# A change to a kernel

A Trainium2 kernel in raw Bass. Each change is traced through the code before it is run; then its result is given, and at the end why.

## The inputs

From the reference program:

~~~python
D_MODEL = 2048
BATCH = 1
SEQ = 256
DEPTH = 1
MLA_HEADS = 8
QK_NOPE = 128
QK_ROPE = 64
V_HEAD = 128
Q_LORA = 512
KV_LORA = 512
ROPE_THETA = 10000.0
SWA_Q_HEADS = 16
SWA_KV_HEADS = 2
SWA_GROUP = SWA_Q_HEADS // SWA_KV_HEADS
SWA_HEAD_DIM = 64
WINDOW = 128
BLOCK = 128
REL_BUCKETS = 32
REL_MAX_DIST = 128
MLP_HIDDEN = 4 * D_MODEL
EPS = 1e-6
MLA_WIDTH = MLA_HEADS * V_HEAD
SWA_WIDTH = SWA_Q_HEADS * SWA_HEAD_DIM
MIX_WIDTH = MLA_WIDTH + SWA_WIDTH
SWA_KV_WIDTH = SWA_KV_HEADS * SWA_HEAD_DIM
IN_WIDTH = Q_LORA + KV_LORA + QK_ROPE + SWA_WIDTH + 2 * SWA_KV_WIDTH
IN_SPLIT_POINTS = (
    Q_LORA,
    Q_LORA + KV_LORA,
    Q_LORA + KV_LORA + QK_ROPE,
    Q_LORA + KV_LORA + QK_ROPE + SWA_WIDTH,
    Q_LORA + KV_LORA + QK_ROPE + SWA_WIDTH + SWA_KV_WIDTH,
)
SGU_WIDTH = D_MODEL // 2
SGU_CHUNK = 128
SGU_GROUPS = 8
SGU_GROUP_DIM = SGU_WIDTH // SGU_GROUPS
HY_WIDTH = D_MODEL // 2
HY_ORDER = 2
HY_SHORT = 3
HY_EMB = 33
HY_BANDS = (HY_EMB - 1) // 2
def setup_inputs(seed=0):
    out = dict(first_inputs(seed))
    for name, value in second_inputs(seed + 1).items():
        if name != "x":
            out[name + "_2"] = value
    return out
def setup_inputs(seed=0):
    import zlib
    import numpy as np
    out = dict(_drawn_inputs(seed))
    spreads = {}
    factors = {'attn_norm': 3.325,
     'q_a_norm': 8.0,
     'kv_a_norm': 6.016,
     'sinks': 8.0,
     'b_ada_2': 8.0,
     'b_in_2': 8.0,
     'sgu_ln_g_2': 192.368,
     'sgu_ln_b_2': 200.0,
     'sgu_b_2': 200.0,
     'hy_conv_w_2': 2.876,
     'hy_conv_b_2': 8.0,
     'hy_w1_2': 7.767,
     'hy_b1_2': 8.0,
     'hy_w2_2': 6.526,
     'hy_b2_2': 8.0,
     'hy_freq_2': 8.0,
     'hy_w3_2': 5.813,
     'hy_skip_2': 2.994,
     'w_branch_b_2': 2.927,
     'b_o_2': 200.0,
     'ln1_b_2': 2.831,
     'b_m1_2': 8.0,
     'b_m2_2': 8.0,
     'ln2_b_2': 2.749,
     'sgu_w_2': 3.071}
    for name, (base, spread) in spreads.items():
        noise = np.random.default_rng([zlib.crc32(name.encode()), seed]).standard_normal(out[name].shape)
        drawn = base * np.exp(spread * noise) if base else spread * noise
        out[name] = __import__('jax').numpy.asarray(drawn.astype(out[name].dtype))
    for name, factor in factors.items():
        out[name] = (out[name] * factor).astype(out[name].dtype)
    return out
~~~

## The kernel

This version passes the check below. Parts that the changes do not touch are left out, as marked.

~~~python
import math
from contextlib import ExitStack
import concourse.bass as bass
import numpy as np
from concourse import mybir
F32 = mybir.dt.float32
F32R = mybir.dt.float32r
I32 = mybir.dt.int32
BF16 = mybir.dt.bfloat16
ALU = mybir.AluOpType
ACT = mybir.ActivationFunctionType
AX = mybir.AxisListType
P = 128
D = 2048
S = 256
NB = S // P
DC = D // P
Q_LORA = 512
KV_LORA = 512
# ... lines 20 to 23 left out
SWH = 16
# ... lines 25 to 29 left out
SGUC = 8
HYC = 24
# ... lines 32 to 35 left out
TILE = 2048
RING = 4
T_IN, T_QB, T_KVB, T_WOUT = 0, 20, 23, 27
T_MLP1 = 43
T_Z = 171
T_BA, T_BB, T_WO, T_MLP2 = 243, 251, 259, 275
# ... lines 42 to 45 left out
U_BA, U_BB, U_WO, U_MLP2 = 132, 140, 148, 156
QT, QU = 32, 16
N_ADA = 96
ADA_Q = 12
# ... lines 50 to 63 left out
    for t0, t1, u0, steps in (
        (T_IN, T_QB, U_IN, 16), (T_QB, T_WOUT, U_QB, 4), (T_WOUT, T_BA, U_WOUT, 16),
        (T_BA, T_WO, U_BA, 8), (T_WO, N_TILES, U_WO, 16),
    ):
# ... lines 68 to 93 left out
def _program(nc, dram, out, ctx):
    names = {}
    def sem(name):
        if name not in names:
            names[name] = ctx.enter_context(nc.semaphore(name))
        return names[name]
    A0 = -(-nc.sbuf_base // 64) * 64
    ctx.enter_context(nc.sbuf_tensor("arena", [P, 53200], F32))
    def at(name, shape, dt, off):
        return nc.alloc_sbuf_tensor_at(name, shape, dt, offset=A0 + off)
    K = 1024
    stage = at("stage", [P, RING, TILE], F32, 0)
    w_hi = at("w_hi", [P, 2, TILE], F32R, 32 * K)
    w_lo = at("w_lo", [P, 2, TILE], F32R, 48 * K)
    xs = at("xs", [P, DC, 2 * S], F32R, 64 * K)
    resid = at("resid", [P, DC, S], F32, 96 * K)
    H = 112 * K
    hs = at("hs", [P, DC, 2 * S], F32R, H)
    Z = 144 * K
# ... lines 113 to 117 left out
    mod = at("mod", [P, 96], F32, o + 1024)
    fold = at("fold", [P, DC], F32, o + 1408)
    mask = at("mask", [P, 3 * P], F32, o + 1504)
    g2b = at("g2b", [P, DC], F32, o + 3040)
# ... lines 122 to 128 stand in the diff
    c_raw = at("c_raw", [P, 2 * LC, S], F32, H + 16 * K)
    steps = at("steps", [P, 16, P], BF16, H + 24 * K)
    v_tok = at("v_tok", [P, NB, NH * P], F32, H + 24 * K)
    bias = at("bias", [P, SWH, 3 * P], F32, Z)
# ... lines 133 to 139 left out
    v_swa = at("v_swa", [P, S], F32, Z + 33 * K)
# ... lines 141 to 143 left out
    tev = at("tev", [P, 2, 2, S], F32, Z + 50 * K)
    r_x = at("r_x", [P, S], F32, Z + 38 * K)
    r_q = at("r_q", [P, S], F32, Z + 39 * K)
    r_kv = at("r_kv", [P, S], F32, Z + 40 * K)
# ... lines 148 to 165 left out
    gate_b = at("gate_b", [P, DC, S], F32, Z)
    z_h = at("z_h", [P, HYC, S], F32, Z + 16 * K)
    z_u = at("z_u", [P, SGUC, S], F32, Z + 16 * K)
    z_v = at("z_v", [P, SGUC, S], F32, Z + 24 * K)
# ... lines 170 to 173 left out
    mixacc = at("mixacc", [P, DC, S], F32, H)
# ... lines 175 to 197 left out
    ps = ctx.enter_context(nc.psum_tensor("ps", [P, 8, 512], F32))
    def prob_of(b):
        return prob_a if b % 2 == 0 else prob_b if b < NPAIR else prob_c
    def col(name, i=0, n=1, parts=P):
        return cols[0:parts, bass.ds(i + COLS[name], n)]
    def f(ap):
        return ap.bitcast(F32)
# ... lines 205 to 217 stand in the diff
        ws = dram["wstream"]
        sp.dma_start(cols[:], dram["cols"]).then_inc(sem("cols_loaded"), 16)
        def load(n, slot, q=0):
            sp.dma_start(stage[:, slot, :], ws[n]).then_inc(loaded[slot], 16)
        for g in range(4):
            sp.dma_start(resid[:, 4 * g:4 * g + 4], dram["xT"][:, 4 * g:4 * g + 4]).then_inc(sem(f"x_loaded_{g}"), 16)
# ... lines 224 to 259 left out
    def _(pool):
# ... lines 261 to 278 left out
        def load_w3(i):
            n, half = divmod(i, 2)
            for d in range(2):
                a = (d * 2 + n) * 1024 + half * 512
                pool.dma_start(w3[:, d, :], dram["w3"][:, a:a + 512]).then_inc(sem("w3_loaded"), 16)
        load_w3(0)
        pool.wait_ge(tile_done, T_BA)
# ... lines 286 to 290 left out
        for i in range(1, 4):
            pool.wait_ge(sem("filters_made"), i)
            load_w3(i)
    @blk.tensor
    def _(pe):
        def gemm_tile(u, rhs, k0, nj, first, last, wpar, upar, off, ready):
            if first and not (isinstance(u, int) and u < 2):
                pe.wait_ge(psum_free, u - 1)
            for j in range(nj):
                if ready is not None and j % 4 == 0:
# ... lines 301 to 320 stand in the diff
            if T_WOUT <= w < T_WOUT + 4:
                starts = not ends
            else:
                starts = nu == 2 or nj == 8 and (first_unit(w - 1)[0] != u if w else True)
            uu = u if q is None else u + QU * q
            pe.wait_ge(lo_ready, (w if q is None else w + QT * q) + 1)
            for i in range(nu):
                k0 = 0 if starts else 8
                if i:
                    mm.then_inc(sem("half_done"), 1)
                mm = gemm_tile(uu + i, rhs, k0, nj, starts, ends, w % 2, (u + i) % 2, i * 1024, ready)
            mm.then_inc(tile_done, 1)
        def stats(src, n, first, last, bank=4):
            for i in range(n):
                mm = pe.matmul(ps[:, bank, 0:S], ones[:], src[:, i, :], start=(first and i == 0),
                               stop=(last and i == n - 1))
            return mm
# ... lines 338 to 343 left out
        def mix_made(g):
            return evac_done, U_BB + 2 * (g + 1)
        def swa_scores(b):
            for h in range(2):
                a = slice(64 * h, 64 * h + 64)
                for c0, qb, kb in ((0, 0, 0), (P, 1, 0), (2 * P, 1, 1)):
                    mm = pe.matmul(ps[:, 4 + h, c0:c0 + P], q_swa[a, b, qb * P:qb * P + P],
                                   k_swa[a, kb * P:kb * P + P], start=True, stop=True)
            return mm
        def mla_scores(b):
            for h in range(2):
# ... lines 355 to 357 left out
                for c0, qb, n in ((0, 0, P), (P, 1, S)):
                    o2 = ps[:, 4 + h, c0:c0 + n]
# ... lines 360 to 362 left out
                    mm = pe.matmul(o2, q_rope[a, 2 * s + 1, qc], k_rope[a, 1, 0:n], start=False, stop=True)
            return mm
        def turn_probs(b):
            prob = prob_of(b)
            for h in range(2):
                for j in range(3):
                    i = 3 * h + j
                    mm = pe.transpose(ps[:, 6 + i // 4, (i % 4) * P:(i % 4) * P + P], prob[:, h, j * P:j * P + P],
                                      ident[:])
            return mm
        def swa_values(b):
            for h in range(2):
                a = slice(64 * h, 64 * h + 64)
                o2 = ps[64 * h:64 * h + 64, 6, :]
                pe.matmul(o2[:, 0:P], vs_tok[:, 0, a], prob_t[:, 3 * h, :], start=True, stop=True)
                pe.matmul(o2[:, P:S], vs_tok[:, 0, a], prob_t[:, 3 * h + 1, :], start=True, stop=False)
                mm = pe.matmul(o2[:, P:S], vs_tok[:, 1, a], prob_t[:, 3 * h + 2, :], start=False, stop=True)
            return mm
        def mla_values(b):
            for h in range(2):
                hd = 2 * b + h
                a = slice(hd * P, hd * P + P)
                o2 = ps[:, 6 + h, :]
                pe.matmul(o2[:, 0:P], v_tok[:, 0, a], prob_t[:, 3 * h, :], start=True, stop=True)
                pe.matmul(o2[:, P:S], v_tok[:, 0, a], prob_t[:, 3 * h + 1, :], start=True, stop=False)
                mm = pe.matmul(o2[:, P:S], v_tok[:, 1, a], prob_t[:, 3 * h + 2, :], start=False, stop=True)
# ... lines 389 to 483 left out
        def quarter(q, t0, u0, made, sums=None):
# ... lines 485 to 556 left out
        def filter_spectrum(i):
# ... lines 558 to 560 left out
            for m in range(4):
                for j in range(2):
                    mm = pe.matmul(ps[:, m, :], dft[:, j, m * P:m * P + P], h_sd[:, m // 2, j, :], start=(j == 0),
                                   stop=(j == 1 and m != 2))
                if m == 2:
                    for j in range(2):
                        mm = pe.matmul(ps[:, m, :], nyq[:], h_sd[:, 0, j, :], start=False, stop=(j == 1))
            mm.then_inc(sem("spectrum_made"), 1)
        def input_spectrum(i):
            pe.wait_ge(sem("u_ready"), i + 1)
            for m in range(4):
                for j in range(2):
                    a = dft_u[:, j, :] if m == 2 else dft[:, j, m * P:m * P + P]
                    mm = pe.matmul(ps[:, 4 + m, :], a, u_tok[:, j, :], start=(j == 0), stop=(j == 1))
            mm.then_inc(sem("u_spectrum"), 1)
        def back(i):
            pe.wait_ge(sem("y_made"), i + 1)
            for c in range(4):
                for m in range(4):
                    mm = pe.matmul(ps[:, 4 + c // 2, (c % 2) * S:(c % 2) * S + S], y_spec[:, m, c * P:c * P + P],
# ... lines 581 to 621 left out
    def _(act):
        done = [0]
        def link(ins):
            ins.then_inc(sem("act_step"), 1)
            done[0] += 1
            act.wait_ge(sem("act_step"), done[0])
        def split(w, q=None, places=0):
            n = place(w)
            land = 16 * (n // RING + 1)
            act.wait_ge(loaded[n % RING], land if q is None else 16 * (places // RING) * q + land)
            if q is not None:
                act.wait_ge(tile_done, QT * q + w - 1)
# ... lines 634 to 648 stand in the diff
            act.wait_ge(sem("var_ready"), roots[0])
            act.activation(vb[:], va[:], ACT.Sqrt).then_inc(sem("root_ready"), 1)
        act.wait_ge(sem("cols_loaded"), 16)
        for g in range(4):
            act.wait_ge(sem(f"x_loaded_{g}"), 16)
            for i in range(4 * g, 4 * g + 4):
                act.activation(xs[:, i, 0:S], resid[:, i, :], ACT.Copy, scale=col("attn_norm", i)).then_inc(
# ... lines 656 to 658 left out
        for g in range(4):
            if g >= 2:
                act.wait_ge(sem("x_summed"), g - 1)
            act.activation(sq[:, g % 2], resid[:, 4 * g:4 * g + 4, :], ACT.Square).then_inc(sem("x_squared"), 1)
# ... lines 663 to 672 left out
        def take_turned(b):
# ... lines 674 to 678 left out
            act.activation(prob_t[:, 4:6], ps[:, 7, 0:2 * P].rearrange("p (a b) -> p a b", b=P), ACT.Copy).then_inc(
                sem("probs_t_ready"), 1)
        def latent(i):
            act.wait_ge(evac_done, U_IN + 8 + 2 * i)
            act.activation(sq[:, i], c_raw[:, 4 * i:4 * i + 4, :], ACT.Square).then_inc(sem("c_squared"), 1)
            for c in range(LC):
                act.activation((c_q, c_kv)[i][:, c, 0:S], c_raw[:, 4 * i + c, :], ACT.Copy,
                               scale=col(("q_a_norm", "kv_a_norm")[i], c)).then_inc(sem("c_hi"), 1)
        def swa_out(b):
            act.wait_ge(sem("values_ready"), b + 1)
            act.activation(q_swa[:, b, :], ps[:, 6, 0:S], ACT.Copy).then_inc(sem("attn_out"), 1)
        for w in range(T_IN, T_QB):
# ... lines 691 to 694 left out
                softmax_exp(b)
                act.activation(st[:, 22:26], st[:, 18:22], ACT.Exp).then_inc(sem("sink_exp"), 1)
# ... lines 697 to 704 stand in the diff
                    act.activation(t[:], t[:], ACT.Sin).then_inc(sem("angle_done"), 1)
            if 1 <= b <= NPAIR:
                swa_out(b - 1)
            if w == SWA_0 - 1:
                act.wait_ge(sem("vs_turned"), 1)
                act.activation(vs_tok[:], ps[:, 7, 0:S].rearrange("p (a b) -> p a b", b=P), ACT.Copy).then_inc(
                    sem("vs_taken"), 1)
            if w == T_QB - 3:
                latent(0)
            if w == T_QB - 1:
                root()
        latent(1)
        act.wait_ge(tile_done, T_QB)
        act.wait_ge(sem("attn_out"), NPAIR)
# ... lines 719 to 727 stand in the diff
                j = w - (MLA_0 - 3)
                act.wait_ge(sem("v_turned"), j + 1)
                act.activation(v_tok[:, :, 4 * j * P:4 * (j + 1) * P], ps[:, 6:8, :], ACT.Copy).then_inc(
                    sem("v_taken"), 1)
        def mla_out(b):
            act.wait_ge(sem("values_ready"), b + 1)
            h = NH + 2 * (b - NPAIR)
            act.activation(xs[:, h:h + 2, 0:S], ps[:, 6:8, 0:S], ACT.Copy).then_inc(sem("y_hi_ready"), 1)
        def m_square(g):
            act.wait_ge(evac_done, U_WOUT + 2 * (g + 1))
            if g >= 2:
                act.wait_ge(sem("m_summed"), g - 1)
            act.activation(sq[:, g % 2], resid[:, 4 * g:4 * g + 4, :], ACT.Square).then_inc(sem("m_squared"), 1)
        for w in range(T_WOUT, T_MLP1):
# ... lines 742 to 750 left out
            if w == T_WOUT + 2:
                for b in range(NPAIR + 2, LAST_PAIR + 1):
                    take_turned(b - 1)
                    if b < LAST_PAIR:
                        softmax_exp(b)
# ... lines 756 to 768 stand in the diff
                act.wait_ge(sem("c_loaded"), 16)
                act.activation(cond[:], c_row[:], ACT.Exp, scale=-1.0).then_inc(sem("cond_exp"), 1)
        root()
        for g in range(4):
            act.wait_ge(sem("m_scaled"), g + 1)
            for i in range(4):
                act.activation(xs[:, 4 * g + i, 0:S], nrm[:, g % 2, i, :], ACT.Copy,
                               scale=col("mlp_norm", 4 * g + i)).then_inc(sem("xs_hi"), 1)
        def f_square(g):
            act.wait_ge(evac_done, U_Z - 8 + 2 * (g + 1))
            if g >= 2:
                act.wait_ge(sem("f_summed"), g - 1)
            act.activation(sq2[:, g % 2], resid[:, 4 * g:4 * g + 4, :], ACT.Square).then_inc(sem("f_squared"), 1)
        def mlp_quarter(q, t0, u0, ups, places, squares=False):
            for l in range(QT):
# ... lines 784 to 790 stand in the diff
                if not isinstance(q, int) or t0 + l + 2 + QT * q < N_TILES:
# ... lines 792 to 799 stand in the diff
            mlp_quarter(q, T_MLP1, U_MLP1, 0, QS)
        mlp_quarter(3, T_MLP1, U_MLP1, 0, QS, True)
        root()
        for g in range(4):
            act.wait_ge(sem("nrm_ready"), g + 1)
            act.activation(xs[:, 4 * g:4 * g + 4, 0:S], nrm[:, g % 2], ACT.Copy).then_inc(sem("nrm_hi"), 1)
        for w in range(T_Z, T_BA):
            split(w + 2)
            u, nu, ends, _ = first_unit(w)
            i = u - U_Z
            if w == T_Z + 12:
                act.wait_ge(sem("v_centered"), 1)
# ... lines 812 to 829 stand in the diff
                j = (w - T_Z - 16) // 2
                act.wait_ge(sem("vn_turned"), j + 1)
                act.activation(vn_tok[:, j].rearrange("p (a b) -> p a b", a=2), ps[:, 6:8, :], ACT.Copy).then_inc(
                    sem("vn_taken"), 1)
            if w == T_Z + 27:
                act.wait_ge(sem("gated"), 1)
                act.activation(y_a[:, :, 0:S], z_v[:], ACT.Copy).then_inc(sem("ya_hi"), 1)
# ... lines 837 to 843 stand in the diff
            if w == T_BA + 3:
                act.wait_ge(sem("delta_loaded"), 16)
                for j in range(NB):
                    act.activation(win[:, :, j, :], delta[:], ACT.Exp, scale=col("negt", j)).then_inc(
                        sem("win_ready"), 1)
        def take_input(i):
# ... lines 850 to 854 left out
            act.activation(u_tok[:], ps[:, 4:6, :], ACT.Copy).then_inc(sem("u_ready"), 1)
# ... lines 856 to 866 left out
        def take_yb(half):
            act.wait_ge(sem("conv_out"), 3 + half)
            act.activation(y_b[:, 4 * half:4 * half + 4, 0:S], z_h[:, 4 * half:4 * half + 4, :],
                           ACT.Copy).then_inc(sem("yb_hi"), 1)
# ... lines 871 to 883 left out
                take_yb(i - 2)
# ... lines 885 to 891 stand in the diff
        for w in range(T_WO, T_MLP2):
# ... lines 893 to 900 stand in the diff
                act.wait_ge(sem(name + "_centered"), g + 1)
                if g >= 2:
                    act.wait_ge(sem(name + "_summed"), g - 1)
                act.activation(sq[:, g % 2], resid[:, 4 * g:4 * g + 4, :], ACT.Square).then_inc(
# ... lines 905 to 907 left out
        for g in range(4, 8):
            act.wait_ge(sem("nrm_ready"), g + 1)
            act.activation(xs[:, 4 * g - 16:4 * g - 12, 0:S], nrm[:, g % 2], ACT.Copy).then_inc(sem("nrm_hi"), 1)
        with act.Fori(0, 3) as q:
            mlp_quarter(q, T_MLP2, U_MLP2, 2 * QU, QT)
        mlp_quarter(3, T_MLP2, U_MLP2, 2 * QU, QT)
# ... lines 914 to 919 left out
    def _(dve):
        done = [0]
        def link(ins):
            ins.then_inc(sem("vec_step"), 1)
            done[0] += 1
            dve.wait_ge(sem("vec_step"), done[0])
        tt, ts, stt = dve.tensor_tensor, dve.tensor_scalar, dve.scalar_tensor_tensor
        def split(w, q=None):
            n = place(w)
            dve.wait_ge(hi_ready, w + 1 if q is None else QT * q + w + 1)
            tt(w_lo[:, w % 2, :], stage[:, n % RING, :], f(w_hi[:, w % 2, :]), ALU.subtract).then_inc(lo_ready, 1)
        def rsqrt(bank, n, eps, dst, k):
            link(ts(va[:], ps[:, bank, 0:S], 1.0 / n, eps, ALU.mult, ALU.add))
            dve.nop().then_inc(sem("var_ready"), 1)
# ... lines 934 to 937 left out
            link(ts(vc[:], vc[:], -0.5, 1.5, ALU.mult, ALU.add))
# ... lines 939 to 961 stand in the diff
                dve.wait_ge(sem(f"x_loaded_{i // 4}"), 16)
            dve.wait_ge(sem("xs_hi"), i + 1)
            ins = stt(xs[:, i, S:2 * S], resid[:, i, :], col("attn_norm", i), f(xs[:, i, 0:S]), ALU.mult,
                      ALU.subtract)
            if i % 4 == 3:
                ins.then_inc(sem("xs_ready"), 1)
# ... lines 968 to 1008 left out
        def latent(i):
            for c in range(LC):
                dve.wait_ge(sem("c_hi"), LC * i + c + 1)
                dst = (c_q, c_kv)[i]
                ins = stt(dst[:, c, S:2 * S], c_raw[:, 4 * i + c, :], col(("q_a_norm", "kv_a_norm")[i], c),
                          f(dst[:, c, 0:S]), ALU.mult, ALU.subtract)
            ins.then_inc(sem(("cq_split", "ckv_split")[i]), 1)
        def positions():
# ... lines 1017 to 1024 left out
            link(ts(ang[:], pos_f[:], col("inv"), None, ALU.mult))
# ... lines 1026 to 1028 left out
        for w in range(T_IN, T_QB):
            b = w - SWA_0
            if 0 <= b < NPAIR:
                softmax_max(b, SWA_SCALE, bias[:, 2 * b:2 * b + 2, :], True)
            if 0 <= b < NPAIR:
                softmax_norm(b, True)
            if w:
# ... lines 1036 to 1046 stand in the diff
                    elif i == 5:
# ... lines 1048 to 1054 stand in the diff
                ch = w - 2
                dve.wait_ge(sem("bias_summed"), ch + 1)
                for g in range(4):
                    a = ch * 64 + g * 16
                    ins = tt(bias[:, :, a:a + 16], ps[:, 4 + g, 0:16 * SWH].rearrange("p (k h) -> p h k", h=SWH),
                             mask[:, a:a + 16].unsqueeze(1).broadcast_to([P, SWH, 16]), ALU.add)
                ins.then_inc(sem("bias_taken"), 1)
            if 1 <= w <= 6:
                ch = w - 1
                part, half = divmod(ch, 2)
# ... lines 1065 to 1070 left out
                stt(steps[:], pq, col("thr"), pk, ALU.subtract, ALU.is_ge).then_inc(sem("steps_ready"), 1)
# ... lines 1072 to 1077 left out
        def rope(x1, x2, signal):
# ... lines 1079 to 1083 left out
            link(tt(x2, rope_tmp[:, 2, :], rope_tmp[:, 3, :], ALU.add))
            if signal is not None:
                dve.nop().then_inc(signal, 1)
        for w in range(T_QB, T_WOUT):
            u0, nu, ends, _ = first_unit(w)
# ... lines 1089 to 1095 stand in the diff
                elif i < 6:
                    dst = q_rope[:, 2 * i - 8:2 * i - 6, :]
                elif i < 10:
# ... lines 1099 to 1105 stand in the diff
                    dve.nop().then_inc(sem("c_taken"), 2)
                if i in (4, 5):
                    dve.wait_ge(evac_done, u + 1)
                    rope(dst[:, 0, :], dst[:, 1, :], sem("rope_done") if i == 5 else None)
            if w == T_QB + 1:
# ... lines 1111 to 1122 left out
        for w in range(T_WOUT, T_MLP1):
# ... lines 1124 to 1131 left out
            if w == T_WOUT + 2:
# ... lines 1133 to 1136 left out
                    mla_lo(b - 1)
            if w < T_MLP1 - 1:
# ... lines 1139 to 1147 stand in the diff
                dve.wait_ge(sem("cond_exp"), 1)
                link(ts(cond[:], cond[:], 1.0, None, ALU.add))
            if T_WOUT + 7 <= w < T_WOUT + 11:
                a = slice((w - T_WOUT - 7) * 512, (w - T_WOUT - 6) * 512)
                link(dve.reciprocal(cond[:, a], cond[:, a]))
            if w == T_WOUT + 11:
                dve.wait_ge(sem("mod_cleared"), 1)
                link(tt(cond[:], cond[:], c_row[:], ALU.mult))
        dve.wait_ge(evac_done, U_MLP1)
        dve.wait_ge(sem("m_summed"), 4)
        rsqrt(4, D, EPS, vb[:], 4)
        for g in range(5):
            if g < 4:
                if g >= 2:
                    dve.wait_ge(sem("xs_ready"), 4 + g - 1)
                tt(nrm[:, g % 2], resid[:, 4 * g:4 * g + 4, :], over(vb, 4), ALU.mult).then_inc(sem("m_scaled"), 1)
            if g:
                for i in range(4 * g - 4, 4 * g):
                    dve.wait_ge(sem("xs_hi"), DC + i + 1)
                    ins = stt(xs[:, i, S:2 * S], nrm[:, (g - 1) % 2, i % 4, :], col("mlp_norm", i),
                              f(xs[:, i, 0:S]), ALU.mult, ALU.subtract)
                ins.then_inc(sem("xs_ready"), 1)
        def condition(w, q=None):
            n = place(w) + 1
            kind, a = ORDER[n]
            if kind == "a":
                land = 16 * (n // RING + 1)
                dve.wait_ge(loaded[n % RING], land if q is None else 16 * (QS // RING) * q + land)
                src = stage[:, n % RING, :]
                dst = mod[:, a:a + 1] if q is None else mod[:, bass.ds(ADA_Q * q + a, 1)]
                stt(src, src, 1.0, cond[:], ALU.mult, ALU.mult, accum_out=dst).then_inc(ada_mac, 1)
        def mlp_quarter(q, t0, u0, ups, second):
            for l in range(QT):
                late = isinstance(q, int) and l == QT - 1
                if not late:
                    if not isinstance(q, int) or t0 + l + 2 + QT * q < N_TILES:
                        split(t0 + l + 2, q)
                    if not second:
                        condition(t0 + l + 2, q)
                if l % 2:
# ... lines 1188 to 1201 stand in the diff
                                ins = stt(resid[:, c + i, :], t[:, i, :], mod[:, 80 + c + i:81 + c + i],
# ... lines 1203 to 1209 stand in the diff
        with dve.Fori(0, 3) as q:
            mlp_quarter(q, T_MLP1, U_MLP1, 0, False)
        mlp_quarter(3, T_MLP1, U_MLP1, 0, False)
        dve.wait_ge(ada_mac, N_ADA // 2)
        link(tt(mod[:, 0:48], mod[:, 0:48], col("b_ada", 0, 48), ALU.add))
# ... lines 1215 to 1220 stand in the diff
        def modulated_lo(g, base):
            dve.wait_ge(sem("nrm_hi"), base + g + 1)
            tt(xs[:, 4 * g:4 * g + 4, S:2 * S], nrm[:, g % 2], f(xs[:, 4 * g:4 * g + 4, 0:S]),
               ALU.subtract).then_inc(sem("xs_ready"), 1)
        def modulate(g, sh, sc):
            if g >= 2:
                dve.wait_ge(sem("xs_ready"), (8 if sh == 0 else 12) + g - 1)
            for i in range(4 * g, 4 * g + 4):
                ins = ts(nrm[:, g % 2, i % 4, :], resid[:, i, :], mod[:, sc + i:sc + i + 1],
                         mod[:, sh + i:sh + i + 1], ALU.mult, ALU.add)
            ins.then_inc(sem("nrm_ready"), 1)
        for g in range(4):
            link(tt(resid[:, 4 * g:4 * g + 4, :], resid[:, 4 * g:4 * g + 4, :], over(vb, 4), ALU.mult))
# ... lines 1234 to 1237 left out
        for w in range(T_Z, T_BA):
            split(w + 2)
# ... lines 1240 to 1253 stand in the diff
                                ALU.add))
                        link(stt(z_h[:, k, 1:S], t[:, c, 0:S - 1], col("conv_w", k), z_h[:, k, 1:S], ALU.mult,
                                 ALU.add))
                        ins = stt(z_h[:, k, 0:S - 1], t[:, c, 1:S], col("conv_w", 2 * HYC + k), z_h[:, k, 0:S - 1],
                                  ALU.mult, ALU.add)
                    ins.then_inc(evac_done, 1)
            if w == T_Z + 11:
                dve.wait_ge(evac_done, U_Z + 4)
                dve.wait_ge(sem("v_meaned"), 1)
                link(ts(va[:], ps[:, 4, 0:S], 1.0 / 1024, None, ALU.mult))
                tt(z_v[:], z_v[:], over(va, SGUC), ALU.subtract).then_inc(sem("v_centered"), 1)
            if w == T_Z + 14:
# ... lines 1266 to 1268 left out
                for i in range(SGUC):
                    ins = ts(z_v[:, i, :], z_v[:, i, :], col("sgu_g", i), col("sgu_b", i), ALU.mult, ALU.add)
# ... lines 1271 to 1277 left out
            if w == T_Z + 26:
                tt(z_v[:], z_v[:], z_u[:], ALU.mult).then_inc(sem("gated"), 1)
            if w == T_Z + 29:
                dve.wait_ge(sem("ya_hi"), 1)
                tt(y_a[:, :, S:2 * S], z_v[:], f(y_a[:, :, 0:S]), ALU.subtract).then_inc(sem("sgu_done"), 1)
        dve.wait_ge(ada_mac, N_ADA)
        link(tt(mod[:, 48:96], mod[:, 48:96], col("b_ada", 48, 48), ALU.add))
        link(ts(mod[:, 64:80], mod[:, 64:80], 1.0, None, ALU.add))
        tt(g2b[:], mod[:, 80:96], col("b_m2", 0, DC), ALU.mult)
        link(tt(fold[:], mod[:, 64:80], col("ln1_b", 0, DC), ALU.mult))
        tt(mod[:, 48:64], mod[:, 48:64], fold[:], ALU.add)
        tt(mod[:, 64:80], mod[:, 64:80], col("ln1_g", 0, DC), ALU.mult)
        link(stt(g2b[:], col("ln1_b", 0, DC), ALPHA, g2b[:], ALU.mult, ALU.add))
        ts(fold[:], col("ln1_g", 0, DC), ALPHA, None, ALU.mult)
        for w in range(T_BA, T_BB):
# ... lines 1293 to 1301 stand in the diff
                link(ts(hid_b[:], ps[0:64, 4, 0:S], col(("hb1", "hb2")[i], 0, 1, 64), col("freq", 0, 1, 64), ALU.add,
                        ALU.mult))
                turn_back(hid_a[:], hid_b[:], hid_n[:], 0.0, sem("hid_arg"))
        def decay(i):
            n, half = divmod(i, 2)
# ... lines 1307 to 1310 left out
            else:
                dve.wait_ge(tile_done, T_BB)
# ... lines 1313 to 1329 left out
        def gate(i):
            n, half = divmod(i, 2)
            dve.wait_ge(sem("conv_made"), i + 1)
            for c in range(4):
                k = 4 * half + c
                ins = stt(z_h[:, k, :], z_h[:, k, :], col("skip", 8 * n + k),
# ... lines 1336 to 1357 left out
        def mix_lo(u):
            c = 2 * (u - U_BB)
            dve.wait_ge(sem("mix_hi"), u - U_BB + 1)
            tt(xs[:, c:c + 2, S:2 * S], tev[:, u % 2], f(xs[:, c:c + 2, 0:S]), ALU.subtract).then_inc(evac_done, 1)
        for w in range(T_BB, T_WO):
            split(w + 2)
# ... lines 1364 to 1372 stand in the diff
            if w < T_MLP2 - 1:
                split(w + 2)
# ... lines 1375 to 1385 stand in the diff
            for g in range(4):
                tt(resid[:, 4 * g:4 * g + 4, :], resid[:, 4 * g:4 * g + 4, :], over(va, 4),
# ... lines 1388 to 1390 left out
            for g in range(4):
                link(tt(resid[:, 4 * g:4 * g + 4, :], resid[:, 4 * g:4 * g + 4, :], over(vb, 4), ALU.mult))
                if name == "ln2":
                    for i in range(4 * g, 4 * g + 4):
                        ts(resid[:, i, :], resid[:, i, :], col("ln2_g", i), col("ln2_b", i), ALU.mult,
                           ALU.add).then_inc(sem("out_ready"), 1)
# ... lines 1397 to 1401 left out
        dve.wait_ge(evac_done, U_MLP2)
        layer_norm("ln1", 7)
        modulated_lo(3, 4)
        for i in range(DC):
            ins = ts(resid[:, i, :], resid[:, i, :], fold[:, i:i + 1], g2b[:, i:i + 1], ALU.mult, ALU.add)
# ... lines 1407 to 1424 left out
def lay_out(a):
# ... lines 1426 to 1444 left out
    first = np.concatenate([tiles_of(w_in, 10, D), tiles_of(w_qb, 6, Q_LORA), tiles_of(kvb, 8, KV_LORA),
                            wo, *mlp(a["w_up"], a["w_down"])])
    order = np.r_[D // 2:D, 0:D // 2, D // 2 * 5:D // 2 * 5 + 2 * D, D:D // 2 * 5]
    second = np.concatenate([tiles_of(a["w_in_2"][0][:, order], 36, D), tiles_of(a["w_branch_a_2"][0], 8, D // 2),
# ... lines 1449 to 1452 left out
    at = np.array([place(i) for i in range(N_TILES)])
# ... lines 1454 to 1480 left out
    before = np.where(k > q, 0.0, MASKED).astype(f32)
# ... lines 1482 to 1527 left out
~~~

## The check

Each version is built for the chip and then run in the instruction-level simulator with its race detector on. The run must end, and the outputs must be finite and agree with the reference within bounds. A version can fail by a data race, a semaphore race, a deadlock, NaN or inf, wrong values, a read of memory that it has not written, or a refusal by the build. The simulator fills memory that was never written with NaN and refuses most reads of bytes that still belong to an earlier tile.

## Change 1, to the kernel above

~~~diff
--- before.py
+++ after.py
@@ -122,7 +122,8 @@
     va = at("va", [P, S], F32, o + 3104)
     vb = at("vb", [P, S], F32, o + 4128)
     vc = at("vc", [P, S], F32, o + 5152)
-    assert o + 6176 <= 53200 * 4
+    g1b = at("g1b", [P, DC], F32, o + 6176)
+    assert o + 6240 <= 53200 * 4
     nrm = at("nrm", [P, 2, 4, S], F32, H)
     c_q = at("c_q", [P, LC, 2 * S], F32R, H)
     c_kv = at("c_kv", [P, LC, 2 * S], F32R, H + 8 * K)
@@ -205,13 +206,21 @@
     loaded = [sem(f"weights_loaded_{i}") for i in range(RING)]
     hi_ready, lo_ready = sem("hi_ready"), sem("lo_ready")
     tile_done = sem("tile_done")
-    cross_ready = sem("cross_ready")
+    relu_ready = sem("relu_ready")
     psum_free = sem("psum_free")
     evac_done = sem("evac_done")
     squared, act_hi = sem("squared"), sem("act_hi")
     ada_mac = sem("ada_mac")
     def freed(e, w):
         e.wait_ge(lo_ready, w + 1)
+    def acc(u):
+        b = 2 * (u % 2)
+        return ps[:, b:b + 2, 0:S]
+    def summed(e, u, w, q=None):
+        if T_QB <= w < T_WOUT and u % 2 == 0:
+            e.wait_ge(sem("half_done"), w - T_QB + 1)
+        else:
+            e.wait_ge(tile_done, w + 1 if q is None else QT * q + w + 1)
     blk = ctx.enter_context(nc.Block())
     @blk.sync
     def _(sp):
@@ -301,20 +310,12 @@
                     pe.wait_ge(*ready((k0 + j) // 4))
                 for c in range(2):
                     a = off + (j * 2 + c) * P
-                    o2 = ps[:, 2 * upar + c, :]
+                    o2 = ps[:, 2 * upar + c, 0:S]
                     k = k0 + j
-                    def high(stop):
-                        return pe.matmul(o2, w_hi[:, wpar, a:a + P], rhs[:, k, :], start=(first and j == 0),
-                                         stop=stop)
-                    def low():
-                        return pe.matmul(o2[:, S:2 * S], w_lo[:, wpar, a:a + P], rhs[:, k, 0:S], start=False,
-                                         stop=False)
-                    if last and j == nj - 1:
-                        low()
-                        mm = high(True)
-                    else:
-                        high(False)
-                        mm = low()
+                    hi, lo = w_hi[:, wpar, a:a + P], w_lo[:, wpar, a:a + P]
+                    pe.matmul(o2, hi, rhs[:, k, 0:S], start=(first and j == 0), stop=False)
+                    pe.matmul(o2, hi, rhs[:, k, S:2 * S], start=False, stop=False)
+                    mm = pe.matmul(o2, lo, rhs[:, k, 0:S], start=False, stop=(last and j == nj - 1))
             return mm
         def tile(w, rhs, q=None, ready=None):
             u, nu, ends, nj = first_unit(w)
@@ -634,15 +635,18 @@
             elif w >= 2:
                 act.wait_ge(tile_done, w - 1)
             act.activation(w_hi[:, w % 2, :], stage[:, n % RING, :], ACT.Copy).then_inc(hi_ready, 1)
-        def take_cross(u, w, q=None):
-            if T_QB <= w < T_WOUT and u % 2 == 0:
-                act.wait_ge(sem("half_done"), w - T_QB + 1)
+        def take_relu(u, w, q, second):
+            summed(act, u, w, q)
+            act.wait_ge(evac_done, QU * q + u - 1)
+            if second:
+                for c in range(2):
+                    ins = act.activation(tev[:, u % 2, c], acc(u)[:, c], ACT.Relu,
+                                         bias=col("b_m1", 16 * q + 2 * (u - U_MLP2) + c))
             else:
-                act.wait_ge(tile_done, w + 1 if q is None else QT * q + w + 1)
-            if q is not None or u >= 2:
-                act.wait_ge(evac_done, u - 1 if q is None else QU * q + u - 1)
-            b = 2 * (u % 2)
-            act.activation(tev[:, u % 2], ps[:, b:b + 2, S:2 * S], ACT.Copy).then_inc(cross_ready, 1)
+                ins = act.activation(tev[:, u % 2], acc(u), ACT.Relu)
+            ins.then_inc(psum_free, 1)
+            act.wait_ge(psum_free, QU * q + u + 1)
+            act.nop().then_inc(relu_ready, 1)
         roots = [0]
         def root():
             roots[0] += 1
@@ -697,8 +701,6 @@
             if w:
                 split(w + 2)
             u, nu, ends, _ = first_unit(w)
-            if ends:
-                take_cross(u, w)
             if w == 3:
                 for i, t in enumerate((sin, cos)):
                     act.wait_ge(sem("angle_ready"), i + 1)
@@ -719,9 +721,7 @@
         act.activation(xs[:, 0:NH, 0:S], q_swa[:], ACT.Copy).then_inc(sem("swa_hi"), 1)
         for w in range(T_QB, T_WOUT):
             u, nu, ends, _ = first_unit(w)
-            take_cross(u, w)
             split(w + 2)
-            take_cross(u + 1, w)
             if w == T_QB:
                 root()
             if w in (MLA_0 - 3, MLA_0 - 2):
@@ -756,13 +756,10 @@
                     mla_out(b - 1)
             u, nu, ends, _ = first_unit(w)
             if w == T_MLP1 - 1:
-                take_cross(u, w)
                 m_square(3)
                 split(w + 2)
                 continue
             split(w + 2)
-            if ends:
-                take_cross(u, w)
             if w in (T_WOUT + 4, T_WOUT + 8, T_WOUT + 12):
                 m_square((w - T_WOUT - 4) // 4)
             if w == T_WOUT + 4:
@@ -784,7 +781,6 @@
                 if squares and l in (20, 24, 28):
                     f_square((l - 20) // 4)
                 if squares and l == QT - 1:
-                    take_cross(u0 + l // 2, t0 + l, q)
                     f_square(3)
                     split(t0 + l + 2, q, places)
                     continue
@@ -792,8 +788,8 @@
                     split(t0 + l + 2, q, places)
                 if l % 2:
                     j = l // 2
-                    take_cross(u0 + j, t0 + l, q)
                     if j < QU // 2:
+                        take_relu(u0 + j, t0 + l, q, t0 == T_MLP2)
                         act.wait_ge(squared, QU // 2 * q + ups + j + 1)
                         act.activation(hs[:, 2 * j:2 * j + 2, 0:S], tev[:, j % 2], ACT.Copy).then_inc(act_hi, 1)
         with act.Fori(0, 3) as q:
@@ -812,18 +808,23 @@
                 for g in range(2):
                     act.activation(sq[:, g], z_v[:, 4 * g:4 * g + 4, :], ACT.Square).then_inc(sem("v_squared"), 1)
             if ends:
-                take_cross(u, w)
-                if i < 24:
-                    act.wait_ge(sem("z_ready"), i + 1)
-                    if i < 4:
-                        dst, fn = z_v[:, 2 * i:2 * i + 2, :], ACT.Gelu
-                    elif i < 8:
-                        dst, fn = z_u[:, 2 * i - 8:2 * i - 6, :], ACT.Gelu
-                    elif i < 16:
-                        dst, fn = mixacc[:, 2 * i - 16:2 * i - 14, :], ACT.Sigmoid
-                    else:
-                        dst, fn = gate_b[:, 2 * i - 32:2 * i - 30, :], ACT.Sigmoid
-                    act.activation(dst, tev[:, u % 2], fn).then_inc(evac_done, 1)
+                summed(act, u, w)
+                if i < 4:
+                    dst, fn = z_v[:, 2 * i:2 * i + 2, :], ACT.Gelu
+                elif i < 8:
+                    dst, fn = z_u[:, 2 * i - 8:2 * i - 6, :], ACT.Gelu
+                elif i < 16:
+                    dst, fn = mixacc[:, 2 * i - 16:2 * i - 14, :], ACT.Sigmoid
+                elif i < 24:
+                    dst, fn = gate_b[:, 2 * i - 32:2 * i - 30, :], ACT.Sigmoid
+                else:
+                    act.wait_ge(evac_done, u - 1)
+                    dst, fn = tev[:, u % 2], ACT.Identity
+                for c in range(2):
+                    ins = act.activation(dst[:, c, :], acc(u)[:, c], fn, bias=col("b_in", 2 * i + c))
+                ins.then_inc(psum_free, 1)
+                act.wait_ge(psum_free, u + 1)
+                act.nop().then_inc(evac_done if i < 24 else sem("z_ready"), 1)
             if w == T_Z + 14:
                 root()
             if w in (T_Z + 16, T_Z + 18):
@@ -837,7 +838,6 @@
         for w in range(T_BA, T_BB):
             if w < T_BB - 2:
                 split(w + 2)
-            take_cross(U_BA + w - T_BA, w)
             if w in (T_BA + 2, T_BA + 5):
                 act.wait_ge(sem("hid_arg"), (w - T_BA + 1) // 3)
                 act.activation(hid[:], hid_a[:], ACT.Sin).then_inc(sem("hid_sin"), 1)
@@ -885,7 +885,6 @@
         for w in range(T_BB, T_WO):
             split(w + 2)
             u = U_BB + w - T_BB
-            take_cross(u, w)
             act.wait_ge(sem("mix_ready"), u - U_BB + 1)
             c = 2 * (u - U_BB)
             act.activation(xs[:, c:c + 2, 0:S], tev[:, u % 2], ACT.Copy).then_inc(sem("mix_hi"), 1)
@@ -893,8 +892,6 @@
             u, nu, ends, _ = first_unit(w)
             if w < T_MLP2 - 1:
                 split(w + 2)
-            if ends:
-                take_cross(u, w)
         split(T_MLP2 + 1)
         def centered(name):
             for g in range(4):
@@ -939,23 +936,12 @@
             link(tt(dst, vb[:], vc[:], ALU.mult))
         def over(r, n):
             return r[:].unsqueeze(1).broadcast_to([P, n, S])
-        def banks(u, half):
-            b = 2 * (u % 2)
-            return ps[:, b:b + 2, half * S:(half + 1) * S]
-        def gather(u, q=None, bias=None):
-            uu = u if q is None else QU * q + u
-            dve.wait_ge(cross_ready, uu + 1)
-            if q is not None or u >= 2:
-                dve.wait_ge(evac_done, uu - 1)
-            t = tev[:, u % 2]
-            if bias is None:
-                tt(t, banks(u, 0), t, ALU.add).then_inc(psum_free, 1)
-            else:
-                for c in range(2):
-                    ins = stt(t[:, c, :], banks(u, 0)[:, c, :], bias(c), t[:, c, :], ALU.add, ALU.add)
-                ins.then_inc(psum_free, 1)
-            dve.wait_ge(psum_free, uu + 1)
-            return t
+        def took(ins, u):
+            ins.then_inc(psum_free, 1)
+            dve.wait_ge(psum_free, u + 1)
+        def took_done(ins, u):
+            took(ins, u)
+            dve.nop().then_inc(evac_done, 1)
         dve.wait_ge(sem("cols_loaded"), 16)
         for i in range(DC):
             if i % 4 == 0:
@@ -1036,11 +1022,12 @@
                 split(w + 2)
             u, nu, ends, _ = first_unit(w)
             if ends:
-                t = gather(u)
+                summed(dve, u, w)
+                t = acc(u)
                 i = u - U_IN
                 if i == 0:
                     tt(k_swa[:], t[:, 0, :], r_x[:], ALU.mult)
-                    tt(v_swa[:], t[:, 1, :], r_x[:], ALU.mult).then_inc(evac_done, 1)
+                    took_done(tt(v_swa[:], t[:, 1, :], r_x[:], ALU.mult), u)
                 else:
                     if i < 5:
                         dst = q_swa[:, 2 * i - 2:2 * i, :]
@@ -1048,7 +1035,7 @@
                         dst = k_rope[:]
                     else:
                         dst = c_raw[:, 2 * i - 12:2 * i - 10, :]
-                    tt(dst, t, over(r_x, 2), ALU.mult).then_inc(evac_done, 1)
+                    took_done(tt(dst, t, over(r_x, 2), ALU.mult), u)
             if w == 1:
                 positions()
             if 2 <= w <= 7:
@@ -1089,7 +1076,8 @@
             for u in range(u0, u0 + nu):
                 if u > u0:
                     split(w + 2)
-                t = gather(u)
+                summed(dve, u, w)
+                t = acc(u)
                 i = u - U_QB
                 if i < 4:
                     dst = q_nope[:, 2 * i:2 * i + 2, :]
@@ -1099,7 +1087,7 @@
                     dst = v_feat[:, 2 * i - 12:2 * i - 10, :]
                 else:
                     dst = k_nope[:, 2 * i - 20:2 * i - 18, :]
-                tt(dst, t, over(r_q if i < 6 else r_kv, 2), ALU.mult).then_inc(evac_done, 1)
+                took_done(tt(dst, t, over(r_q if i < 6 else r_kv, 2), ALU.mult), u)
                 if i == 1:
                     dve.wait_ge(sem("c_summed"), 2)
                     rsqrt(5, KV_LORA, EPS, r_kv[:], 3)
@@ -1139,9 +1127,9 @@
                 split(w + 2)
             u, nu, ends, _ = first_unit(w)
             if ends:
-                t = gather(u)
+                summed(dve, u, w)
                 c = 2 * (u - U_WOUT)
-                tt(resid[:, c:c + 2, :], t, resid[:, c:c + 2, :], ALU.add).then_inc(evac_done, 1)
+                took_done(tt(resid[:, c:c + 2, :], acc(u), resid[:, c:c + 2, :], ALU.add), u)
             if w == T_MLP1 - 1:
                 split(w + 2)
             if w == T_WOUT + 6:
@@ -1188,14 +1176,15 @@
                     j = l // 2
                     u = u0 + j
                     if j < QU // 2:
-                        bias = (lambda c: col("b_m1", 16 * q + 2 * j + c)) if second else None
-                        t = gather(u, q, bias)
-                        stt(t, t, 0.0, t, ALU.max, ALU.mult).then_inc(squared, 1)
+                        t = tev[:, u % 2]
+                        dve.wait_ge(relu_ready, QU // 2 * q + ups + j + 1)
+                        tt(t, t, t, ALU.mult).then_inc(squared, 1)
                         dve.wait_ge(act_hi, QU // 2 * q + ups + j + 1)
                         tt(hs[:, 2 * j:2 * j + 2, S:2 * S], t, f(hs[:, 2 * j:2 * j + 2, 0:S]),
                            ALU.subtract).then_inc(evac_done, 1)
                     else:
-                        t = gather(u, q)
+                        summed(dve, u, t0 + l, q)
+                        t = acc(u)
                         c = 2 * j - QU
                         if second:
                             for i in range(2):
@@ -1203,7 +1192,7 @@
                                           resid[:, c + i, :], ALU.mult, ALU.add)
                         else:
                             ins = tt(resid[:, c:c + 2, :], t, resid[:, c:c + 2, :], ALU.add)
-                        ins.then_inc(evac_done, 1)
+                        took_done(ins, QU * q + u)
                 if late and not second:
                     split(t0 + l + 2, q)
                     condition(t0 + l + 2, q)
@@ -1215,6 +1204,7 @@
         link(ts(mod[:, 16:32], mod[:, 16:32], 1.0, None, ALU.add))
         tt(mod[:, 16:32], mod[:, 16:32], col("final_norm", 0, DC), ALU.mult)
         ts(fold[:], col("final_norm", 0, DC), ALPHA, None, ALU.mult)
+        link(tt(g1b[:], mod[:, 32:48], col("b_o", 0, DC), ALU.mult))
         dve.wait_ge(evac_done, U_Z)
         dve.wait_ge(sem("f_summed"), 4)
         rsqrt(4, D, EPS, vb[:], 5)
@@ -1240,14 +1230,13 @@
             condition(w + 2)
             if w < T_Z + DC:
                 i = w - T_Z
-                ts(resid[:, i, :], resid[:, i, :], fold[:, i:i + 1], None, ALU.mult)
+                ts(resid[:, i, :], resid[:, i, :], fold[:, i:i + 1], g1b[:, i:i + 1], ALU.mult, ALU.add)
             u, nu, ends, _ = first_unit(w)
             if ends:
                 i = u - U_Z
-                t = gather(u, None, lambda c: col("b_in", 2 * i + c))
-                if i < 24:
-                    dve.nop().then_inc(sem("z_ready"), 1)
-                else:
+                if i >= 24:
+                    dve.wait_ge(sem("z_ready"), i - 23)
+                    t = tev[:, u % 2]
                     for c in range(2):
                         k = 2 * (i - 24) + c
                         link(ts(z_h[:, k, :], t[:, c, :], col("conv_w", HYC + k), col("conv_b", k), ALU.mult,
@@ -1293,9 +1282,9 @@
             if w < T_BB - 2:
                 split(w + 2)
             u = U_BA + w - T_BA
-            t = gather(u)
+            summed(dve, u, w)
             c = 2 * (u - U_BA)
-            tt(mixacc[:, c:c + 2, :], mixacc[:, c:c + 2, :], t, ALU.mult).then_inc(evac_done, 1)
+            took_done(tt(mixacc[:, c:c + 2, :], mixacc[:, c:c + 2, :], acc(u), ALU.mult), u)
             if w in (T_BA + 1, T_BA + 4):
                 i = (w - T_BA) // 3
                 dve.wait_ge(sem("hid_pre"), i + 1)
@@ -1364,9 +1353,11 @@
             u = U_BB + w - T_BB
             if w > T_BB:
                 mix_lo(u - 1)
-            t = gather(u)
+            summed(dve, u, w)
+            t = tev[:, u % 2]
+            dve.wait_ge(evac_done, u - 1)
             c = 2 * (u - U_BB)
-            link(tt(t, t, gate_b[:, c:c + 2, :], ALU.mult))
+            took(tt(t, acc(u), gate_b[:, c:c + 2, :], ALU.mult), u)
             tt(t, t, mixacc[:, c:c + 2, :], ALU.add).then_inc(sem("mix_ready"), 1)
         mix_lo(U_WO - 1)
         for w in range(T_WO, T_MLP2):
@@ -1375,11 +1366,12 @@
             u, nu, ends, _ = first_unit(w)
             if ends:
                 c = 2 * (u - U_WO)
-                t = gather(u, None, lambda i: col("b_o", c + i))
+                summed(dve, u, w)
+                t = acc(u)
                 for i in range(2):
                     ins = stt(resid[:, c + i, :], t[:, i, :], mod[:, 32 + c + i:33 + c + i], resid[:, c + i, :],
                               ALU.mult, ALU.add)
-                ins.then_inc(evac_done, 1)
+                took_done(ins, u)
         def layer_norm(name, k):
             dve.wait_ge(sem(name + "_meaned"), 1)
             link(ts(va[:], ps[:, 4, 0:S], 1.0 / D, None, ALU.mult))
~~~

### Trace

1. Hunks in order.
 - `g1b`, 64 bytes at o + 6176; the assert moves to 6240.
 - `relu_ready` replaces `cross_ready`; `acc(u)` is columns 0:S of banks 2·(u%2) and the next; `summed` waits on `half_done` or `tile_done`.
 - PE: three matmuls per (j, c), all into 0:S.
 - ACT: `take_cross` goes; `take_relu` reads PSUM, writes `tev`, raises `psum_free` and then `relu_ready`.
 - Every `take_cross` call goes. In Z, ACT evacuates and raises `psum_free`, then `evac_done` (i < 24) or `z_ready`.
 - DVE: `gather` goes; `took`/`took_done` raise `psum_free`, wait for it, then raise `evac_done`.
 - `b_o` moves into `g1b`, added in the `resid` scaling. DVE now reads PSUM directly in IN, QB, WOUT, MLP down, BA, BB and WO.

2. Space. The arena is 53200·4 bytes, and the build's assert checks `o + 6240` against it. `o` is set in a left-out line. The growth is 64 bytes after `vc`, which ends at 5152 + 1024 = 6176, so `g1b` overlaps nothing printed.

3. Arithmetic of the GEMM. Formerly hi·(hi|lo) filled 512 columns, lo·hi was added to the upper half, and the halves were summed later. Now hi·hi, hi·lo and lo·hi all add into 256 columns. Only the first carries `start` at j = 0; the PSUM page says `first_mm` clears the bank's bits and later matmuls add. One unit owns banks 2·upar and 2·upar + 1, with c choosing the bank, so the two groups never share one. The sum is the same.

4. Operands. `tt(dst, t, over(r_x, 2), ALU.mult)` has one PSUM input and one SBUF input, as does every new DVE form that reads PSUM; the VectorE limit of one PSUM tensor input holds. The squared step is `tt(t, t, t)` on SBUF. ACT reads PSUM with a `[P,1]` bias, which its engine takes. `16 * q + ...` in `col` goes through `bass.ds`, as the old DVE bias did.

5. Values. relu(x + b)·relu(x + b) equals the old max(x, 0)·x. For `b_o`: `resid·fold + g·b_o`, then `acc·g + resid`, which matches (acc + b_o)·g. `g1b` is linked after `mod[:, 32:48]` receives `b_ada`, itself linked. Z biases `2 * i + c` match the old lambda. No wrong value here.

6. `psum_free` now has two incrementers. Does every wait on it still mean one thing? Its old sole source was DVE. The waits are PE's `psum_free, u - 1`, ACT's `psum_free, QU * q + u + 1`, and DVE's `psum_free, u + 1`. Each handover between engines needs an order.

7. Handover ACT to DVE inside a quarter: global units 7 and 8. DVE at j = 7 runs `dve.wait_ge(relu_ready, ...)`, and ACT raises `relu_ready` after its own wait on `psum_free`. Unit 8's DVE increment is later in DVE's queue. Ordered.

8. Handover Z to BA: DVE waits `z_ready` for i = 35 before U_BA, and ACT raises that after its `psum_free` wait. Ordered. WOUT to MLP1: at w = T_MLP1 − 1 DVE performs `took_done` and only then `split(w + 2)`, the lo half of T_MLP1 + 1; PE cannot finish the first MLP unit before it. Ordered. For the static q = 3, `late` puts `split` after `took_done`, so Z's first unit is ordered too.

9. Handover between quarters inside `Fori(0, 3)`. There q is not an int, so `late` is False. Take q = 0 of MLP1, call its last unit L (j = 15, DVE) and the next quarter's first unit N = L + 1 (ACT). N's tiles are l = 32 and 33.
 - DVE at l = 30: `split` of tile 32.
 - DVE at l = 31: `split` of tile 33, `condition`, then `summed`, then `took_done` for L.
 So both lo halves that N needs are released before L is evacuated.

10. Can PE finish N before L is evacuated? PE's wait for N is `psum_free >= N - 1`, that is units through L − 1. `lo_ready` for tile 33 is already raised. N uses the other bank pair. The printed lines let PE raise `tile_done` for tile 33 with L's read still outstanding; lines 485 to 556, where `quarter` stands, are left out.

11. Can ACT then consume N? `take_relu` runs `summed` (tile 33 done) and `act.wait_ge(evac_done, QU * q + u - 1)`, which is N − 1: evacuations of units through L − 1 only. ACT's `split` waits are `loaded` and `tile_done`. `loaded` follows slot release by `lo_ready` or `ada_mac`; for tile 35, the split ACT makes just before N, a slot four places back holds at latest tile 34's predecessors or an ada block. Could it be tile 34? No: 34 is at most a few places before 35, and with RING = 4 the released entry is four places earlier, so the latest tile possible is 34 only if three ada blocks lie between. ORDER's definition is not printed; 12 ada blocks over 32 tiles makes that spacing unlikely. `condition` at l = 31 also precedes `took_done`.

12. Consequence. Let `psum_free` stand at N − 1 with L and N both pending. ACT's increment for N can come first and make it N. DVE's wait for L is `L + 1` = N, which is now met by ACT's increment rather than by DVE's own instruction. `dve.nop().then_inc(evac_done, 1)` then goes before L's addition into `resid` is known complete. One threshold can be met by either of two unordered increments.

13. Does that also let PE overwrite L's bank? Unit N + 1 needs `lo_ready` of tile 34, whose `split` is at DVE's l = 0 of the next trip, behind `took_done` of L. Queue order issues it behind L's read, and DVE is strict FIFO, but the only wait between is the one from step 12. The semaphore fault of step 12 stands.

14. MLP2 runs the same Fori with the same split-before-took order, so the place repeats. The old code had no such place, as only DVE raised `psum_free`.

15. Remaining: BB orders `tev` by `mix_lo(u - 1)` and `evac_done`; `q_swa`, `c_raw` and the others keep their `evac_done` signal after `took`. `half_done` in `summed` counts w − T_QB + 1 per tile, as before. IN's first units wait on `psum_free` from DVE alone. These close.

16. Weighing. Bounds, operands and arithmetic hold. The fault is the Fori quarter boundary: ACT's increment of `psum_free` for N is unordered with DVE's for L, and DVE's wait can be met by either. Numbers would probably come out right under usual timing, since L's read is short, but a detector of semaphore orders is forecast to object. The residual doubt is a wait in the left-out `quarter`.

Verdict before the run: it fails with a semaphore race (chance of passing: 30 in 100).

### Result

The version failed with a semaphore race.

~~~text
SemaphoreRace: Activation (I-17305) increments semaphore 108:psum_free from 48 to 49 and is not ordered after DVE (I-19966)'s wait for it >= 48, which can be met by DVE (I-19962) (incremented it to 48) and also by this update: on hardware the wait may pass after either.
~~~

## Trying a fix

Steps 9 to 12 found this fault, and step 14 its repeat in MLP2. U_MLP1 is 32, so L is unit 47, whose `took` makes DVE wait for 48; Activation's 48 to 49 is unit 48's `take_relu`. That increment needs L's `evac_done`, raised after the wait.

~~~diff
--- before.py
+++ after.py
@@ -638,5 +638,5 @@
         def take_relu(u, w, q, second):
             summed(act, u, w, q)
-            act.wait_ge(evac_done, QU * q + u - 1)
+            act.wait_ge(evac_done, QU * q + u)
             if second:
                 for c in range(2):
~~~

ACT now raises `psum_free` for a unit only after DVE has raised `evac_done` for the one before, and for L the `nop` that raises it follows the wait for 48. The line serves both MLPs. Inside a quarter the previous evacuation needs only `act_hi`, already issued, and at the boundary DVE needs no later ACT split, so no cycle appears. The left-out `quarter` and a fault hidden in the later phases remain as risks. Chance of passing: 83 in 100.

The patched version passed the check.

The run confirms the repair in the simulator; the patched version was not run on a chip. It cures the fault in both MLPs, giving up ACT's overlap with DVE's previous evacuation, also at j = 1 to 7, where the race did not need it. "needs only `act_hi`" is false: DVE also waits for `relu_ready`. "for a unit" holds in `take_relu`, not in Z. PE's `quarter` stands in left-out lines, so that it closes no cycle with the new wait rests on the passing run.

## Why change 1 failed

By the check's settled rule, an increment that a `>=` wait did not count is safe if ordered after that wait or after the increments it counted. Before the change DVE's own queue gave that order.

On a chip the wait could pass early, as the message says. Whether data suffers is unclear (not run): PE's next write to unit 47's banks also needs a lo half queued behind that read on DVE.

The trace in hindsight. The forecast before the run of change 1 was right, and by the real cause; steps 9 to 12 decided it.

Step 7 is false in "global units 7 and 8": in the first MLP1 quarter these are units 39 and 40 (j = 7 and 8); its ordering holds. Step 6's list of waits leaves out ACT's wait in Z, `act.wait_ge(psum_free, u + 1)`, which step 8 then uses. Step 1 is false in that `took` raises `evac_done`: only `took_done` does, and BB raises it in `mix_lo`. Step 13's "the only wait between" passes over the wait for `hi_ready` in `split` of tile 34; that wait does not cover the read of L.

Step 10 rested on the left-out body of `quarter`, and step 11 on a guess about ORDER ("unlikely"). The failing run settles both for this boundary: no wait there orders the pair. Step 14's repeat in MLP2 follows from the code; the message does not show it. The patch also restores the meaning of PE's `psum_free` wait before N + 1: ACT's rise for N now follows DVE's for L, so that wait counts L by itself.

To carry over. When a change gives a counting semaphore whose waits are all `wait_ge` a second incrementing engine, check each handover between the engines, the loop's back edge included, for an order that puts the next engine's rise after each wait on that semaphore, by whichever engine, that does not count this rise, or after the rises which that wait counts.
